# A change to a kernel

A Trainium2 kernel in Tile. Each change is traced through the code before it is run; then its result is given, and at the end why.

## The inputs

From the reference program:

~~~python
D_MODEL = 1024
BATCH = 1
SEQ = 512
DEPTH = 2
D_FF = 2816
NORM_EPS = 1e-6
FFN_RES_WEIGHT = 0.5
D_CONV = D_MODEL
CONV_WIDTH = 31
CONV_LN_EPS = 1e-5
MLA_HEADS = 8
Q_LORA = 512
KV_LORA = 256
QK_NOPE = 128
QK_ROPE = 64
V_HEAD = 128
ROPE_THETA = 10000.0
Q_BLOCK = 128
IN_COLS = 2 * D_CONV + Q_LORA + KV_LORA + QK_ROPE
OUT_COLS = D_CONV + MLA_HEADS * V_HEAD
RWKV_HEAD = 64
RWKV_HEADS = D_MODEL // RWKV_HEAD
DECAY_LORA = 64
AAA_LORA = 64
GATE_LORA = 128
RWKV_GN_EPS = 64e-5
N_SHIFT_MIX = 6
kernel_name = 'hybrid_conv_mla_rwkv7_macaron'
~~~

The reference program's inputs, by name, type and shape:

~~~text
x: float32 [1, 512, 1024]
positions: int32 [1, 512]
ffn_norm: float32 [2, 2, 1024]
ffn_w_gate: float32 [2, 2, 1024, 2816]
ffn_w_up: float32 [2, 2, 1024, 2816]
ffn_w_down: float32 [2, 2, 2816, 1024]
mix_norm_even: float32 [1, 1024]
w_in: float32 [1, 1024, 2880]
conv_w: float32 [1, 31, 1024]
conv_b: float32 [1, 1024]
conv_ln_g: float32 [1, 1024]
conv_ln_b: float32 [1, 1024]
q_norm: float32 [1, 512]
w_uq: float32 [1, 512, 1536]
kv_norm: float32 [1, 256]
w_ukv: float32 [1, 256, 2048]
w_out: float32 [1, 2048, 1024]
mix_norm_odd: float32 [1, 1024]
time_mu: float32 [1, 6, 1024]
w_r: float32 [1, 1024, 1024]
w_k: float32 [1, 1024, 1024]
w_v: float32 [1, 1024, 1024]
w_o: float32 [1, 1024, 1024]
w0: float32 [1, 1024]
w1: float32 [1, 1024, 64]
w2: float32 [1, 64, 1024]
a0: float32 [1, 1024]
a1: float32 [1, 1024, 64]
a2: float32 [1, 64, 1024]
g1: float32 [1, 1024, 128]
g2: float32 [1, 128, 1024]
k_k: float32 [1, 1024]
k_a: float32 [1, 1024]
r_k: float32 [1, 16, 64]
ln_x_g: float32 [1, 1024]
ln_x_b: float32 [1, 1024]
final_norm: float32 [1024]
~~~

## The kernel

This version passes the check below. Parts that the changes do not touch are left out, as marked.

~~~python
from contextlib import ExitStack, contextmanager
from itertools import zip_longest
import numpy as np
import concourse.bass as bass
import concourse.tile as tile
from concourse import mybir
from concourse.masks import make_identity
F32 = mybir.dt.float32
F32R = mybir.dt.float32r
I32 = mybir.dt.int32
AF = mybir.ActivationFunctionType
ALU = mybir.AluOpType
AX = mybir.AxisListType
P = 128
T = 512
D = 1024
KD = D // P
DFF = 2816
NJ = DFF // P
NORM_EPS = 1e-6
C = 64
NC = T // C
RAW, UNIT = 8, 4
DVE_CONV = 2
AHEAD = 3
# ... lines 26 to 33 stand in the diff
class Weights:
    def __init__(self, k, src, nblocks, name):
        self.k, self.src, self.n, self.name = k, src, nblocks, name
        self.q = self.loaded = 0
        self.raws, self.raw, self.hi, self.lo = [], None, None, None
    def load(self):
# ... lines 40 to 43 left out
        self.raws.append(raw)
        self.loaded += m
    def next(self, n=1):
        k, nc, q = self.k, self.k.nc, self.q
        if q % RAW == 0:
            if self.loaded == q:
                self.load()
            self.raw = self.raws.pop(0)
        if q % UNIT == 0:
            m = min(UNIT, self.n - q)
            part = self.raw[:, (q % RAW) * P : (q % RAW + m) * P]
            self.hi = k.wpool.tile([P, UNIT * P], F32R, tag="whi", name=f"{self.name}h{q}", bufs=k.nsplit)
            self.lo = k.wpool.tile([P, UNIT * P], F32R, tag="wlo", name=f"{self.name}l{q}", bufs=k.nsplit)
            nc.scalar.copy(out=self.hi[:, : m * P], in_=part)
            nc.vector.tensor_sub(self.lo[:, : m * P], part, self.hi[:, : m * P].bitcast(F32))
        self.q += n
        s = slice((q % UNIT) * P, (q % UNIT + n) * P)
        return self.hi[:, s], self.lo[:, s]
class Trunk:
    def __init__(self, tc, ctx, vecs):
        self.tc, self.nc = tc, tc.nc
        nc = self.nc
        self.cpool = ctx.enter_context(tc.tile_pool(name="consts", bufs=1))
        self.dram = ctx.enter_context(tc.tile_pool(name="scratch", bufs=1, space=bass.MemoryType.DRAM))
        self.vecs, self.vec = vecs, {}
        self.load_vectors(self.cpool, "norms")
        self.ident = self.cpool.tile([P, P], F32, name="ident")
        make_identity(nc, self.ident)
        self.ones = self.cpool.tile([P, P], F32, name="ones")
        nc.gpsimd.memset(self.ones, 1.0)
        self.mhalf = self.cpool.tile([P, 8], F32, name="mhalf")
        nc.scalar.activation(out=self.mhalf, in_=self.ones[:, 0:8], func=AF.Copy, scale=-0.5)
        self.rest_mu = self.cpool.tile([P, 6 * KD], F32, name="rest_mu")
        nc.vector.tensor_scalar(out=self.rest_mu, in0=self.col("time_mu", 0, 6 * KD), scalar1=-1.0, scalar2=1.0, op0=ALU.mult, op1=ALU.add)
        self.x = [self.cpool.tile([P, T], F32, name=f"x{f}") for f in range(KD)]
        self.n = 0
        self.nraw, self.nsplit = 3, 4
        self.wpool = ctx.enter_context(tc.tile_pool(name="weights", bufs=1))
        self.xpool = ctx.enter_context(tc.tile_pool(name="operands", bufs=1))
    @contextmanager
    def phase(self, name, bufs, banks):
        self.bufs = bufs
        with self.tc.tile_pool(name=name, bufs=1, reuse_waits="tile") as self.apool:
            with self.psum_banks(name, banks):
                yield
    @contextmanager
    def psum_banks(self, name, banks):
        self.banks = banks
        with self.tc.tile_pool(name=name + "_ps", bufs=1, space=bass.MemoryType.PSUM, reuse_waits="tile") as self.ps:
            yield
    def tile(self, name, tag="t", dt=F32, n=T):
        self.n += 1
        if tag == "xs":
            return self.xpool.tile([P, n], dt, tag=tag, name=f"{name}_{self.n}", bufs=16)
        return self.apool.tile([P, n], dt, tag=tag, name=f"{name}_{self.n}", bufs=self.bufs[tag])
    def small(self, name, n=4, dt=F32):
        self.n += 1
        return self.apool.tile([P, n], dt, tag=f"s{n}", name=f"{name}_{self.n}", bufs=self.bufs.get(f"s{n}", 8))
    def psum(self, name, tag="ps"):
        self.n += 1
        return self.ps.tile([P, T], F32, tag=tag, name=f"{name}_{self.n}", bufs=self.banks[tag])
    def col(self, name, k=0, n=1):
        part, c, _ = COLS[name]
# ... lines 107 to 118 left out
    def split(self, src, name, tag):
        hi, lo = self.tile(name + "h", tag, F32R), self.tile(name + "l", tag, F32R)
        self.nc.scalar.copy(out=hi, in_=src)
        self.nc.vector.tensor_sub(lo, src, hi.bitcast(F32))
        return hi, lo
    def sum_squares(self, tiles, tag="t"):
        nc = self.nc
        sqs = []
        for x in tiles:
            sq = self.tile("sq", tag)
            nc.scalar.activation(out=sq, in_=x, func=AF.Square)
            if len(sqs) == 2:
                nc.vector.tensor_add(sqs[0], sqs[0], sqs.pop())
            sqs.append(sq)
        return sqs
    def token_mean(self, addends, count, tag="pt", eps=0.0):
        nc = self.nc
        ps = self.psum("tf", tag)
# ... lines 137 to 147 left out
    def spread_psum(self, r, tag="t", bank="pt"):
# ... lines 149 to 152 left out
        ps = self.psum("bc", bank)
        nc.tensor.matmul(ps, lhsT=self.ones, rhs=dg, start=True, stop=True)
        return ps
    def await_norm(self, gain, last=False):
        self.n += 1
        self.gain, self.last, self.xs = gain, last, []
        self.squares = [self.cpool.tile([P, T], F32, tag="r", name=f"r{self.n}", bufs=2)]
    def finished(self, f):
# ... lines 161 to 163 left out
        if self.last:
            self.xs.append(self.tile("xg", "xs"))
        else:
            self.xs.append((self.tile("xh", "xs", F32R), self.tile("xl", "xs", F32R)))
            hi, lo = self.xs[-1]
            nc.scalar.activation(out=hi, in_=self.x[f], func=AF.Copy, scale=g)
            nc.vector.scalar_tensor_tensor(out=lo, in0=self.x[f], scalar=g, in1=hi.bitcast(F32), op0=ALU.mult, op1=ALU.subtract)
# ... lines 171 to 194 left out
    def dense_group(self, n, w, xs, tag="ps"):
        out = [self.psum("grp", tag) for _ in range(n)]
        for k, x in enumerate(xs):
            for ps in out:
                self.product(ps, w.next(), x, k == 0, k == len(xs) - 1)
        return out
    def ffn_body(self, name, gu, w_down, coming, out):
        nc = self.nc
        xs = self.xs
        dn = Weights(self, w_down, NJ * KD, name + "dn")
        first = self.dense_group(2 * FIRST, gu, xs)
        r, _ = self.norm()
# ... lines 207 to 222 left out
        for f in range(KD):
# ... lines 224 to 229 left out
            if self.last and f == 5:
                half = self.turned(0)
# ... lines 232 to 255 left out
        nc.scalar.copy(out=sw[0:64, :], in_=src[64:128, :])
        nc.scalar.copy(out=sw[64:128, :], in_=src[0:64, :])
# ... lines 258 to 304 left out
        nc.scalar.copy(out=out.rearrange("p (f u) -> p f u", f=2), in_=a.rearrange("p (u f) -> p f u", f=2))
        return out
    def conv_taps(self, c):
        nc = self.nc
        n, row = T // 2, T // 2 + 3
        ps, e = self.psum("cv", "pt"), self.tile("ce", "p")
        out = self.tile("cv", "cv")
        for half in range(2):
# ... lines 313 to 318 left out
            xs = []
# ... lines 320 to 332 left out
    def mixer_body(self, w_in, w_uq, w_uk, w_uv, w_out_attn, w_out_conv, coming):
        nc = self.nc
        scale = (128 + 64) ** -0.5
        xs = self.xs
# ... lines 337 to 340 left out
        def gated(c):
            ps = []
            for tag in ("ps", "sc"):
                ps.append(first.pop(0) if first else self.psum("cag", tag))
                if c > 1 or c == 1 and tag == "sc":
                    self.dense(ps[-1], w, xs)
            t = self.tile("gl")
            nc.vector.tensor_mul(t, ps[1], r)
            nc.scalar.activation(out=t, in_=t, func=AF.Tanh, scale=0.5)
            nc.vector.scalar_tensor_tensor(out=t, in0=t, scalar=1.0, in1=r, op0=ALU.add, op1=ALU.mult)
            return ps[0], t
        hc = []
        for c in range(DVE_CONV):
            pa, t = gated(c)
            hc.append(self.tile("hc", "cy"))
            nc.vector.scalar_tensor_tensor(out=hc[c], in0=pa, scalar=0.5, in1=t, op0=ALU.mult, op1=ALU.mult)
        for i in range(6):
            ps = self.psum("lat")
            self.dense(ps, w, xs)
            z.append(self.tile("z", "cv"))
            nc.scalar.copy(out=z[i], in_=ps)
        ps = self.psum("kpe")
        self.dense(ps, w, xs)
# ... lines 364 to 367 left out
        for par in range(2):
            kpe.append(self.tile("kpe", "a"))
# ... lines 370 to 372 left out
        for c in range(DVE_CONV, KD):
            self.shifted(c, *gated(c))
            if c > DVE_CONV:
                cs.append(self.conv_taps(c - 1))
        cs.append(self.conv_taps(KD - 1))
        conv = self.conv_out([self.conv_direct(c, hc[c]) for c in range(DVE_CONV)] + cs, w_out_conv)
        next(conv)
        wv = Weights(self, w_uv, 16, "wuv")
        v = [[None] * 2 for _ in range(4)]
        for g in range(2):
            wb = [wv.next(4) for _ in range(2)]
            for b in range(4):
                ps = self.psum("v")
# ... lines 386 to 392 left out
                nc.scalar.copy(out=v[b][g], in_=ps)
        wq, wk = Weights(self, w_uq, 12 * 4, "wuq"), Weights(self, w_uk, 16, "wuk")
        def queries(h):
            nonlocal qpe
            if h % 2 == 0:
                ps = self.psum("qpe")
# ... lines 399 to 401 left out
            psq, psk = self.psum("qn"), self.psum("kn")
            self.dense(psq, wq, xq)
            self.dense(psk, wk, xkv)
            qn, kn = self.tile("qn", "xs"), self.tile("kn", "xs")
            nc.scalar.copy(out=qn, in_=psq)
            nc.scalar.copy(out=kn, in_=psk)
            return qn, kn, qpe
        def scores(h, qn, kn, qpe):
            out = []
            for i in range(4):
                n, q = (i + 1) * P, slice(i * P, (i + 1) * P)
                ps = self.psum("sc", "sc")
# ... lines 414 to 417 left out
                nc.vector.tensor_tensor_reduce(out=p[:, :n], in0=ps[:, :n], in1=self.mask[:, T - n :], scale=-scale,
# ... lines 419 to 422 left out
                out.append(p)
            return out
        def values(h, probs):
            po = self.psum("o")
            for i, p in enumerate(probs):
                n, q = (i + 1) * P, slice(i * P, (i + 1) * P)
                pt = self.psum("pt", "pt")
                for b in range(i + 1):
                    nc.tensor.transpose(pt[:, b * P : (b + 1) * P], p[:, b * P : (b + 1) * P], self.ident)
                pT = self.tile("pT")
                nc.scalar.copy(out=pT[:, :n], in_=pt[:, :n])
                for b in range(i + 1):
                    nc.tensor.matmul(po[:, q], lhsT=v[b][h // 4][:, (h % 4) * P : (h % 4 + 1) * P],
                                     rhs=pT[:, b * P : (b + 1) * P], start=(b == 0), stop=(b == i))
            return self.split(po, "o", "xs")
        qpe, os = None, []
        qk = {h: queries(h) for h in range(AHEAD)}
        probs = scores(0, *qk.pop(0))
        for h in range(8):
            if h + AHEAD < 8:
                qk[h + AHEAD] = queries(h + AHEAD)
            after = scores(h + 1, *qk.pop(h + 1)) if h < 7 else None
            os.append(values(h, probs))
            probs = after
            for _ in range(CONV_STEPS.count(h)):
                next(conv)
        for _ in conv:
# ... lines 450 to 452 left out
        self.close(wo, os, MIX_GROUPS, "ps")
    def close(self, w, xs, groups, tag, old=None):
        f = 0
        for n in groups:
            for ps in self.dense_group(n, w, xs, tag):
                self.nc.vector.tensor_add(self.x[f], (old or self.x)[f], ps)
                self.finished(f)
                f += 1
    def conv_out(self, cs, w_out):
# ... lines 462 to 470 left out
        ys = []
        for c, a in enumerate(cs):
            nc.vector.scalar_tensor_tensor(out=a, in0=a, scalar=self.col("conv_ln_g", c), in1=rs, op0=ALU.mult, op1=ALU.mult)
            y, hi, lo = self.tile("cy", "hp", n=T + 6)[:, :T], self.tile("cyh", "cv", F32R), self.tile("cyl", "cy", F32R)
            nc.scalar.activation(out=y.rearrange("p (u f) -> p f u", f=2), in_=a.rearrange("p (f u) -> p f u", f=2), func=AF.Silu,
                                 bias=self.col("conv_ln_b", c))
            nc.vector.tensor_copy(hi, y)
            nc.vector.tensor_sub(lo, y, hi.bitcast(F32))
            ys.append((hi, lo))
        yield
        wo = Weights(self, w_out, KD * KD, "woc")
        for f in range(KD):
            ps = self.psum("wo", "wo")
            self.dense(ps, wo, ys)
            nc.vector.tensor_add(self.x[f], self.x[f], ps)
            yield
    def time_mix(self, src, coming):
        bufs = {"t": 13, "s": 6, "mx": 2, "q": 4, "so0": 2, "so1": 2, "m": 3}
        with self.phase("rwkv", bufs, {"ps": 2, "xy": 4, "pt": 2}):
            self.load_vectors(self.apool, "rwkv")
            self.time_mix_body(src, coming)
    def keep(self, name, dt=F32, n=T):
# ... lines 493 to 499 stand in the diff
            return out
        self.half_w0 = derived("half_w0", self.col("w0", 0, KD), 0.5, 0.0)
        self.half_a0 = derived("half_a0", self.col("a0", 0, KD), 0.5, 0.0)
        self.half_ka = derived("half_ka", self.col("k_a", 0, KD), 0.5, 0.0)
        self.rest_ka = derived("rest_ka", self.col("k_a", 0, KD), -0.5, 1.0)
        self.neg_kk = derived("neg_kk", self.col("k_k", 0, KD), -1.0, 0.0)
        self.resets = self.apool.tile([P, T], F32, tag="resets", name="resets", bufs=1)
# ... lines 507 to 510 left out
        self.pc = self.keep("pc", n=KD * NC).rearrange("p (f c) -> p f c", f=KD)
        self.kbd = self.dram.tile([NC, 2, P, 4, 2, C], F32, name="kbd")
        self.ard = self.dram.tile([NC // 2, 4, P, 2, 2, 2 * C], F32, name="ard")
        self.ebd, self.ud = (self.dram.tile([NC // 2, 2, P, 4, 2 * C], F32, name=n) for n in ("ebd", "ud"))
        self.ld = [self.dram.tile([C, 2, 4, NC, C], F32, name=f"ld{g}") for g in range(2)]
        self.td = [self.dram.tile([P, 32, 32], F32, name=f"td{g}") for g in range(2)]
        self.tnd = [self.dram.tile([64, 32, 32], F32, name=f"tnd{g}") for g in range(2)]
        spill = self.dram.tile([KD, P, T], F32, name="spill")
        for k in range(KD):
            self.nc.sync.dma_start(out=spill[k], in_=self.x[k])
        hid, hg = self.lora_hidden(src["w_lora1"])
        xn = self.x
        w = {n: Weights(self, src[n], m, n) for n, m in
             (("w_r", 64), ("w_k", 64), ("w_v", 64), ("w_o", 64), ("w_g2", 8))}
        high = self.tc.high_priority
        self.yall = self.keep("ys", n=KD * T).rearrange("p (f t) -> p f t", f=KD)
# ... lines 527 to 533 stand in the diff
        nc.vector.tensor_sub(wa[1], raw, wa[0].bitcast(F32))
        vectors = []
        for f in range(KD):
            nc.scalar.copy(out=self.ys[f], in_=next(k))
            with high():
# ... lines 539 to 595 stand in the diff
        self.product(ps, w.next(), hg, True, True)
        if f % 2 == 0:
# ... lines 598 to 604 stand in the diff
            for k in range(KD):
                if len(xs) <= k:
# ... lines 607 to 613 stand in the diff
        nc = self.nc
        hi, lo = (self.tile(n, "xs", F32R) for n in ("xmh", "xml"))
        t = self.tile("mx", "mx")
        nc.scalar.activation(out=t, in_=xn[k], func=AF.Copy, scale=self.rest_mu[:, c : c + 1])
        nc.vector.scalar_tensor_tensor(out=t[:, 1:], in0=xn[k][:, : T - 1], scalar=self.col("time_mu", c), in1=t[:, 1:],
                                       op0=ALU.mult, op1=ALU.add)
        nc.scalar.copy(out=hi, in_=t)
        nc.vector.tensor_sub(lo, t, hi.bitcast(F32))
        return hi, lo
    def decays(self, f, w, hid):
        nc = self.nc
        pw, pa = self.psum("w", "xy"), self.psum("a", "xy")
        for n, (wp, hp) in enumerate(((0, 0), (0, 1), (1, 0))):
            for ps, q in zip((pw, pa), ROWS):
                nc.tensor.matmul(ps, lhsT=w[wp][q], rhs=hid[hp][q], start=n == 0, stop=n == 2)
        k = self.ys[f]
        s, a, gate, nkk = (self.tile(n) for n in ("s", "a", "gate", "nkk"))
# ... lines 631 to 635 left out
        nc.scalar.activation(out=gate, in_=a, func=AF.Identity, scale=self.half_ka[:, f : f + 1], bias=self.rest_ka[:, f : f + 1])
        nc.vector.tensor_mul(k, k, gate)
        nc.scalar.activation(out=gate, in_=nkk, func=AF.Square)
        n = self.small("nk", 8)
        nc.vector.tensor_scalar_max(n, self.head_sums(gate), 1e-24)
        nc.gpsimd.tensor_tensor(out=n, in0=n, in1=self.mhalf, op=ALU.pow)
        return s, a, gate, nkk, n
    def chunk_vectors(self, f, c, a, e, nkk, n):
        nc = self.nc
        g, i = f // 4, f % 4
        pd, be = self.pb[:, f, :T], self.pb[:, f, T:]
        nc.scalar.activation(out=pd, in_=c, func=AF.Exp, scale=-DECAY)
        nc.scalar.activation(out=c, in_=c, func=AF.Exp, scale=DECAY)
        nc.gpsimd.tensor_copy(self.pc[:, f, :], pd[:, C - 1 :: C])
        nc.scalar.copy(out=e.rearrange("p (h v) -> p h v", v=64), in_=n.unsqueeze(2).to_broadcast([P, 8, 64]))
        inv = self.psum("sp", "pt")
        for b in range(4):
            nc.tensor.transpose(inv[:, b * P : (b + 1) * P], e[:, b * P : (b + 1) * P], self.ident)
        nc.vector.tensor_mul(nkk, nkk, inv)
        nc.vector.scalar_tensor_tensor(out=a, in0=a, scalar=1.0, in1=nkk, op0=ALU.add, op1=ALU.mult)
        nc.vector.scalar_tensor_tensor(out=be, in0=a, scalar=-0.5, in1=c, op0=ALU.mult, op1=ALU.mult)
        al, pv = (t.rearrange("p (c t) -> p c t", c=NC) for t in (nkk, pd))
        nc.vector.tensor_mul(al[:, :, 1:], al[:, :, 1:], pv[:, :, : C - 1])
        nc.vector.tensor_mul(c, c, self.ys[f])
        self.by_chunk(self.ard[:, f // 2, :, f % 2, 0], nkk)
        for j in range(2):
            r = ROWS[j]
            self.by_chunk(self.kbd[:, g, r, i, j], c[r])
            self.by_chunk(self.kbd[:, g, r, i, 1 - j], be[r])
        nc.scalar.copy(out=a, in_=self.chunk_products(be, nkk))
        for j in range(2):
            self.nc.sync.dma_start(out=self.ld[g][:, j, i], in_=a[ROWS[1 - j]].rearrange("p (c t) -> p c t", c=NC))
    def receptance(self, f, pr, ro):
        nc = self.nc
        nc.vector.scalar_tensor_tensor(out=self.ys[f], in0=pr, scalar=self.col("r_k", f), in1=self.ys[f], op0=ALU.mult, op1=ALU.mult)
        nc.vector.tensor_mul(ro, pr, self.pb[:, f, :T])
        return ro
    def readout(self, f, ro):
        nc = self.nc
        self.by_chunk(self.ard[:, f // 2, :, f % 2, 1], ro)
        eb = self.tile("eb", "s")
        nc.vector.tensor_mul(eb.rearrange("p (c t) -> p c t", c=NC), self.chunk_products(self.pb[:, f, T:], ro).rearrange("p (c t) -> p c t", c=NC),
                             self.col("mask", C, C).unsqueeze(1).to_broadcast([P, NC, C]))
        self.by_chunk(self.ebd[:, f // 4, :, f % 4], eb)
    def by_chunk(self, out, t):
        self.nc.sync.dma_start(out=out.rearrange("c p t -> p c t"), in_=t.rearrange("p (c t) -> p c t", c=out.shape[0]))
    def chunk_products(self, a, b):
        ps = self.psum("ab")
        for c in range(NC):
            t = slice(c * C, c * C + C)
            for j in range(2):
                self.nc.tensor.matmul(ps[ROWS[1 - j], t], lhsT=a[ROWS[j], t], rhs=b[ROWS[j], t], start=True, stop=True)
        return ps
    def solve(self, g):
        nc = self.nc
        lt = self.tile("ls", "q", n=1024).rearrange("p (s t) -> p s t", s=32)
        tt = self.tile("ts", "q", n=1024).rearrange("p (s t) -> p s t", s=32)
        for h in range(2):
            s = slice(32 * h, 32 * h + 32)
            self.nc.sync.dma_start(out=lt[64 * h : 64 * h + 64], in_=self.ld[g][s, :, :, :, s].rearrange("s j i c t -> (j i c) s t"))
        nc.gpsimd.memset(tt, 0.0)
        nc.gpsimd.memset(tt.rearrange("p s t -> p (s t)")[:, ::33], 1.0)
        for j in range(31):
            shape = [P, j + 1, 31 - j]
# ... lines 700 to 706 stand in the diff
            tn = self.tile("tn", f"so{g}", n=256).rearrange("p (t s) -> p t s", s=32)
            nc.scalar.copy(out=tn[0:64], in_=tt[0:64, :, t].rearrange("p s t -> p t s"))
            self.nc.sync.dma_start(out=self.tnd[g][:, t], in_=tn[0:64])
    def merge(self, g):
        nc = self.nc
        us = [self.tile("u", "q", n=2 * T).rearrange("p (x t) -> p x t", t=C) for _ in range(2)]
        for n, u in enumerate(us):
            nc.gpsimd.memset(u, 0.0)
            for j in range(2):
                for h in range(2):
                    s, x = slice(32 * h, 32 * h + 32), 64 * h + 32 * j + 16 * n
                    self.nc.sync.dma_start(out=u[ROWS[1 - j]][s, :, s], in_=self.td[g][x : x + 16].rearrange("x s t -> s x t"))
        lq, tq, uq, zq = (self.tile(n).rearrange("p (x t) -> p x t", t=32) for n in ("lq", "tq", "uq", "zq"))
        for n in range(4):
            q, x = slice(32 * n, 32 * n + 32), slice(16 * n, 16 * n + 16)
            self.nc.sync.dma_start(out=lq[q], in_=self.ld[g][0:32].rearrange("s j i c t -> s (j i c) t")[:, x, 32:64])
            self.nc.sync.dma_start(out=tq[q], in_=self.tnd[g][x].rearrange("x t s -> t x s"))
            self.nc.sync.dma_start(out=uq[q], in_=self.td[g][64 + 16 * n : 80 + 16 * n].rearrange("x s t -> s x t"))
        ps = self.psum("z")
        for x in range(16):
            for n in range(4):
                q = slice(32 * n, 32 * n + 32)
                nc.tensor.matmul(ps[q, 32 * x : 32 * x + 32], lhsT=lq[q, x], rhs=tq[q, x], start=True, stop=True)
        nc.scalar.copy(out=zq.rearrange("p x t -> p (x t)"), in_=ps)
        for n in range(4):
            q, j = slice(32 * n, 32 * n + 32), n // 2
            rows = slice(64 - 64 * j, 96 - 64 * j)
            ps = self.psum("u", "pt")
            for x in range(16):
                nc.tensor.matmul(ps[rows, 32 * x : 32 * x + 32], lhsT=zq[q, x], rhs=uq[q, x], start=True, stop=True)
            nc.scalar.copy(out=us[n % 2][rows, :, 32:64], in_=ps[rows].rearrange("p (x t) -> p x t", t=32))
        for i in range(4):
            self.by_chunk(self.ud[:, g, :, i], us[i // 2][:, NC * (i % 2) : NC * (i % 2) + NC].rearrange("p c t -> p (c t)"))
    def values(self, f, pv):
        nc = self.nc
        uv = self.uv[:, f]
        for j in range(2):
            nc.gpsimd.memset(uv[ROWS[1 - j], :, j], 0.0)
        vf = self.tile("vf")
        nc.scalar.copy(out=vf, in_=pv)
        ps = self.psum("vt")
        for c in range(NC):
            for j in range(2):
                h = slice(64 * j, 64 * j + 64)
                nc.tensor.matmul(ps[h, c * 64 : c * 64 + 64], lhsT=vf[:, c * C : c * C + C], rhs=self.col("center", 64 * j, 64),
                                 start=True, stop=True)
        for j in range(2):
            h = slice(64 * j, 64 * j + 64)
            nc.scalar.copy(out=uv[h, :, j], in_=ps[h].rearrange("p (c v) -> p c v", c=NC))
        ps = self.psum("bo", "pt")
        nc.tensor.matmul(ps, lhsT=self.col("same", 0, P), rhs=self.ys[f], start=True, stop=True)
        y = self.ys[f]
        nc.vector.tensor_mul(y, vf, ps)
    def head_sums(self, x):
        ps = self.psum("hs")
# ... lines 762 to 765 left out
    def lora_hidden(self, w_lora):
# ... lines 767 to 770 left out
        hs = [self.psum("hl", t) for t in ("xy", "xy", "ps", "ps")]
        for k in range(KD):
            w = raw[k // 4][:, (k % 4) * 256 : (k % 4 + 1) * 256]
            for shift in range(2):
                wm = self.wpool.tile([P, UNIT * P], F32R, tag=("whi", "wlo")[shift], name=f"wm{k}{shift}", bufs=self.nsplit)
                wh, wl = wm[:, :256], wm[:, 256:]
                for i, cols in ((1, slice(0, 64)), (4, slice(64, P)), (5, slice(P, 256))):
# ... lines 778 to 782 left out
                for n in range(2):
                    q = slice(P * n, P * n + P)
                    self.product(hs[2 * n + shift], (wh[:, q], wl[:, q]), self.xs[k], k == 0, k == KD - 1)
            if k == 2:
                r, _ = self.norm()
        xn = self.x
        for k in range(KD):
            nc.vector.scalar_tensor_tensor(out=xn[k], in0=self.x[k], scalar=self.col("mix_norm_odd", k), in1=r, op0=ALU.mult, op1=ALU.mult)
        t = self.tile("hid")
        hid, gate = ([self.keep(n + p, F32R) for p in "hl"] for n in ("hid", "hg"))
        def combine(t, cur, prev):
            before = self.tile("hp")
            nc.vector.tensor_mul(t, cur, r)
            nc.vector.tensor_mul(before, prev, r)
            nc.vector.tensor_add(t[:, 1:], t[:, 1:], before[:, : T - 1])
        combine(t, *hs[:2])
        nc.scalar.activation(out=t[0:64], in_=t[0:64], func=AF.Tanh)
        nc.scalar.copy(out=hid[0], in_=t)
        nc.vector.tensor_sub(hid[1], t, hid[0].bitcast(F32))
        t = self.tile("hg")
# ... lines 803 to 805 left out
        nc.scalar.copy(out=gate[0], in_=t)
        nc.vector.tensor_sub(gate[1], t, gate[0].bitcast(F32))
        return hid, gate
    def turned(self, h):
        ps = [self.psum("xt", "ps" if h == 0 or b < 3 else "pt") for b in range(4)]
        for i in range(4):
            for b in range(4):
                self.nc.tensor.transpose(ps[b][:, i * P : (i + 1) * P], self.xs[4 * h + i][:, b * P : (b + 1) * P], self.ident)
        return ps
    def final(self, out, ps):
# ... lines 816 to 818 left out
        for i, p in enumerate(ps):
            h, b = i // 4, i % 4
            y = self.tile("y")
            if i % 2:
                nc.scalar.activation(out=y, in_=p, func=AF.Copy, scale=r[:, b : b + 1])
            else:
# ... lines 825 to 836 stand in the diff
                  for n, (t, m) in enumerate(tags)]
        for s in states:
            for j in range(2):
                self.nc.gpsimd.memset(s[ROWS[j], :, 1 - j], 0.0)
        return states
    def place(self, name, p, b):
        return self.k.tile(name, "t" if (p, b) == (0, 0) else "xs")
    def load(self, p, b):
        ar = [self.place("ar", p, b).rearrange("p (i j t) -> p i j t", i=2, j=2) for _ in range(2)]
# ... lines 846 to 853 left out
    def half(t, r=slice(0, P)):
        return t[r, 0:256].rearrange("p (i v) -> p i v", i=4)
    def before(self, c, b):
        k, nc = self.k, self.nc
        lo, hi = ROWS
# ... lines 859 to 863 left out
        now = slice(C * (c % 2), C * (c % 2) + C)
        ps = k.psum("bt")
        for i in range(4):
            nc.tensor.transpose(ps[:, i * P : i * P + P], kb[:, i].rearrange("p j t -> p (j t)"), k.ident)
        bt = k.tile("bt")
        nc.scalar.copy(out=bt, in_=ps)
        ps = k.psum("G")
        for i, j, r, x in self.pairs:
            nc.tensor.matmul(ps[r, P * i : P * i + P], lhsT=kb[r, i, j], rhs=ar[i // 2][r, i % 2, :, now], start=True, stop=True)
        m = self.half(k.tile("m", "m", n=256))
        ps = ps.rearrange("p (i t) -> p i t", i=4)
        def mask(r, part):
            return k.col("mask", C * part, C)[r].unsqueeze(1).to_broadcast([r.stop - r.start, 4, C])
        nc.vector.tensor_mul(m, ps[:, :, 0:C], mask(slice(0, P), 0))
        for j in range(2):
            nc.scalar.copy(out=kb[ROWS[1 - j], :, j], in_=eb[ROWS[1 - j], :, now])
            nc.vector.tensor_mul(kb[ROWS[j], :, j], ps[ROWS[j], :, C:], mask(ROWS[j], 1))
        xy = k.psum("xy", "xy")
        for i in range(4):
            nc.tensor.matmul(xy[lo, P * i : P * i + P], lhsT=m[:, i], rhs=k.uv[:, 4 * b + i, c].rearrange("p j v -> p (j v)"),
                             start=i == 0, stop=False, skip_group_check=True)
        nc.tensor.matmul(xy[hi, 0:2], lhsT=m[:, 0], rhs=k.zero, start=True, stop=False, skip_group_check=True)
        self.ready[c, b] = [a[:, :, :, now] for a in ar], kb, bt, xy
    def chain(self, c, b, ar, kb, bt, xy):
        k, nc, half = self.k, self.nc, self.half
        lo, hi = ROWS
# ... lines 890 to 896 left out
        old, new = (self.states[b][(c + n) % 2] for n in range(2))
        fs = slice(4 * b, 4 * b + 4)
        xp = k.tile("xp")
        xv = xy.rearrange("p (i j v) -> p i j v", i=4, j=2)
        if c:
            for i in range(4):
                for j in range(2):
                    nc.tensor.matmul(xy[ROWS[j], P * i : P * i + P], lhsT=ar[i // 2][:, i % 2, j],
                                     rhs=old[:, i].rearrange("p j v -> p (j v)"), start=False, stop=False, skip_group_check=True)
        for j in range(2):
            nc.scalar.copy(out=half(xp, ROWS[1 - j]), in_=xv[lo, :, j])
        yield
        tx = k.psum("tx", "pt")
        for i, j, r, x in self.pairs:
            nc.tensor.matmul(tx[x, 64 * i : 64 * i + 64], lhsT=u[x, i], rhs=xp[x, 64 * i : 64 * i + 64], start=True, stop=True)
        for j in range(2):
# ... lines 913 to 930 stand in the diff
        nc.scalar.copy(out=y[ROWS[c % 2]], in_=xy[hi])
    def group_norm(self, b):
        k, nc, y = self.k, self.nc, self.y[b]
        sq, n = k.tile("ysq"), k.small("gn", 8)
        nc.scalar.activation(out=sq, in_=y, func=AF.Square)
        nc.vector.tensor_reduce(out=n, in_=sq.rearrange("p (h v) -> p h v", h=8), axis=AX.X, op=ALU.add)
# ... lines 937 to 939 left out
        nc.vector.tensor_mul(yh, yh, n.unsqueeze(2).to_broadcast([P, 8, 64]))
        self.normed[b] = y
    def turn(self, p, b):
        k, nc, y = self.k, self.nc, self.normed[b]
        yt = k.psum("yt", "pt")
# ... lines 945 to 947 left out
        fs, ts = slice(4 * b, 4 * b + 4), slice(p * P, p * P + P)
        for i in range(2):
            nc.vector.tensor_mul(g[:, 2 * i : 2 * i + 2], yt[:, 2 * i : 2 * i + 2], k.gate[2 * b + i][:, :, ts])
        nc.vector.tensor_add(k.yall[:, fs, ts], k.yall[:, fs, ts], g)
    def step(self, *now):
        for c, b in now:
            if c + 1 < NC:
                self.before(c + 1, b)
        for _ in zip_longest(*(self.chain(c, b, *self.ready.pop((c, b))) for c, b in now)):
            pass
        for c, b in now:
            if c % 2 == 0 and c:
                self.turn(c // 2 - 1, b)
            if c % 2:
# ... lines 962 to 976 stand in the diff
        k.await_norm("ffn_norm00")
        k.ffn("ffn00", ins["gu00"], ins["dn00"], ("mix_norm_even",), ins["x"])
        k.mixer(ins["positions"], *(ins[n] for n in ("w_in", "w_uq", "w_uk", "w_uv", "w_out_attn", "w_out_conv")), ("ffn_norm01",))
        k.ffn("ffn01", ins["gu01"], ins["dn01"], ("ffn_norm10",))
        k.ffn("ffn10", ins["gu10"], ins["dn10"], ("mix_norm_odd",))
        k.time_mix(ins, ("ffn_norm11",))
        k.ffn("ffn11", ins["gu11"], ins["dn11"], ("final_norm", True), out=out)
COLS = {}
# ... lines 985 to 991 left out
def _col_layout():
    n = 0
    for part, names in PARTS.items():
# ... lines 995 to 998 left out
        PARTS[part] = slice(start, n)
    return n
NCOLS = _col_layout()
def pack_vectors(inp):
# ... lines 1003 to 1006 left out
    def channels(name, a):
        put(name, np.asarray(a).reshape(-1, P).T)
# ... lines 1009 to 1017 left out
    put("conv_w", np.asarray(inp["conv_w"][0]).T.reshape(KD, P, 31)[:DVE_CONV].transpose(1, 0, 2).reshape(P, -1))
    put("conv_d", np.asarray(inp["conv_b"][0]).reshape(KD, P).T[:, :DVE_CONV])
    i = np.arange(P)
    put("diag", i[:, None] // 8 == np.arange(16)[None, :])
    put("conv_b", np.asarray(inp["conv_b"][0]).reshape(2 * KD, 64).T.repeat(2, 0))
# ... lines 1023 to 1038 left out
def pack_blocks(blocks):
    out = np.zeros((-(-len(blocks) // 16), P, 2048), np.float32)
    for q, b in enumerate(blocks):
        out[q // 16, :, (q % 16) * P : (q % 16 + 1) * P] = b
    return out
def grouped(outputs, nk, *sizes):
    n = 0
    while n < len(outputs):
        size, *sizes = sizes or [1]
        yield from ((k, o) for k in range(nk) for o in outputs[n : n + size])
        n += size
def pack_weights(inp):
    def block(w, k, c):
        return w[k * P : (k + 1) * P, c * P : (c + 1) * P]
    out = {}
    for l in range(2):
        for i in range(2):
            g, u, d = (np.asarray(inp[n][l, i]) for n in ("ffn_w_gate", "ffn_w_up", "ffn_w_down"))
            gu = [(w, j) for j in range(NJ) for w in (g, u)]
            out[f"gu{l}{i}"] = pack_blocks([block(w, k, j) for k, (w, j) in grouped(gu, KD, 2 * FIRST)])
            out[f"dn{l}{i}"] = pack_blocks([block(d, j, f) for f in range(KD) for j in range(NJ)])
    w = np.asarray(inp["w_in"][0])
    half = np.arange(32)
    kpe = 2816 + np.concatenate([half, half, 32 + half, 32 + half])
# ... lines 1063 to 1065 left out
    out["w_in"] = pack_blocks([w[k * P : (k + 1) * P][:, c] for k, c in grouped(cols, KD, 3)])
    w = np.asarray(inp["w_uq"][0])
    cols = []
    for pair in range(4):
        a, b = 2 * pair * 192, (2 * pair + 1) * 192
        cols.append(np.concatenate([a + 128 + half, b + 128 + half, a + 160 + half, b + 160 + half]))
        cols += [a + np.arange(P), b + np.arange(P)]
    out["w_uq"] = pack_blocks([w[k * P : (k + 1) * P][:, c] for c in cols for k in range(4)])
    w = np.asarray(inp["w_ukv"][0])
    out["w_uk"] = pack_blocks([block(w, k, 2 * h) for h in range(8) for k in range(2)])
    out["w_uv"] = pack_blocks([block(w, k, 2 * (4 * g + h) + 1) for g in range(2) for k in range(2) for h in range(4)])
    w = np.asarray(inp["w_out"][0])
    out["w_out_attn"] = pack_blocks([block(w, 8 + k, f) for k, f in grouped(list(range(KD)), KD, *MIX_GROUPS)])
    out["w_out_conv"] = pack_blocks([block(w, k, f) for f in range(KD) for k in range(KD)])
    for n in ("w_r", "w_k", "w_v"):
# ... lines 1081 to 1087 stand in the diff
    out["w_wa"] = np.ascontiguousarray(w)
    w = np.asarray(inp["g2"][0])
    out["w_g2"] = pack_blocks([block(w, 0, f) for f in range(KD)])
    return out
def kernel(**inputs):
    import concourse.bacc as bacc
# ... lines 1094 to 1098 left out
    arrays["x"] = np.ascontiguousarray(inp["x"][0].T.reshape(KD, P, T).transpose(1, 0, 2))
    nc = bacc.Bacc("TRN2", target_bir_lowering=False, num_devices=1)
    ins = {k: nc.dram_tensor(k, a.shape, mybir.dt.from_np(a.dtype), kind="ExternalInput").ap() for k, a in arrays.items()}
    out = nc.dram_tensor("out", (T, D), F32, kind="ExternalOutput").ap()
# ... lines 1103 to 1105 left out
    return np.ascontiguousarray(r.results[0]["out"]).reshape(1, T, D)
~~~

## The check

Each version is built for the chip and then run in the instruction-level simulator with its race detector on. The run must end, and the outputs must be finite and agree with the reference within bounds. A version can fail by a data race, a semaphore race, a deadlock, NaN or inf, wrong values, a read of memory that it has not written, or a refusal by the build. The simulator fills memory that was never written with NaN and refuses most reads of bytes that still belong to an earlier tile. Tile gives a tile its slot at its first write; tiles of one tag take their slots in the order in which the code first writes them, while other ready work may be reordered; a deadlock over slots is found when the kernel is built. The race detector takes semaphore waits and drains, with what follows from them, as order. Queue order serves between TensorE's matmuls and transposes, except in the row-tile case below; on another engine it does not order a compute instruction's write after an earlier compute instruction's read, whatever the distance. It also counts as data races, when nothing orders them, two engines on one PSUM bank and 32-partition quadrant, reads included; two matmuls from different row tiles of one tiling mode into one bank and quadrant; and two Pool instructions in which different Q7 cores both read or both write the same 16 partitions, the cores being counted from each operand's start partition. A wait on an engine's compute instruction covers its earlier compute instructions. Most reads of SBUF or PSUM bytes last written under another tensor's name are refused, padding included.

## Change 1, to the kernel above

~~~diff
--- before.py
+++ after.py
@@ -26,8 +26,7 @@
 CONV_STEPS = 0, 1, 1, 2, 3, 4, 5, 6
 FIRST = 2
 MIX_GROUPS = 1, 1, 1, 1, 1, 3
-RWKV_GROUPS = 4, 4
-LAG = 3
+RWKV_GROUPS = 3, 1, 1, 3
 PROJ_GROUPS = {"w_k": (2, 2, 2, 2), "w_r": (2, 2, 2, 2), "w_v": (2, 2, 2, 2)}
 DECAY = float(np.exp(-0.5))
 ROWS = slice(0, 64), slice(64, P)
@@ -493,7 +492,6 @@
         return self.apool.tile([P, n], dt, tag=name, name=name, bufs=1)
     def time_mix_body(self, src, coming):
         nc = self.nc
-        self.background = []
         def derived(name, src, mul, add):
             out = self.keep(name, n=src.shape[1])
             nc.vector.tensor_scalar(out=out, in0=src, scalar1=mul, scalar2=add, op0=ALU.mult, op1=ALU.add)
@@ -527,7 +525,7 @@
         self.ys = [self.yall[:, f] for f in range(KD)]
         uv = self.keep("uv", n=KD * 2 * T).rearrange("p (f t) -> p f t", f=KD)
         self.pb, self.uv = uv, uv.rearrange("p f (c j v) -> p f c j v", c=NC, j=2)
-        k, r, v = (self.project(xn, m, w[n], PROJ_GROUPS[n], pace) for m, n, pace in ((2, "w_k", 2), (0, "w_r", 2), (3, "w_v", 1)))
+        k, r, v = (self.project(xn, m, w[n], PROJ_GROUPS[n]) for m, n in ((2, "w_k"), (0, "w_r"), (3, "w_v")))
         raw, *wa = (self.tile("wa", "q", dt, n=KD * P) for dt in (F32, F32R, F32R))
         self.nc.sync.dma_start(out=raw, in_=src["w_wa"])
         nc.scalar.copy(out=wa[0], in_=raw)
@@ -539,57 +537,43 @@
                 vectors.append(self.decays(f, [t[:, f * P : (f + 1) * P] for t in wa], hid))
                 if f:
                     self.chunk_vectors(f - 1, *vectors[f - 1])
-            if f == 4:
-                self.background.append(self.solve(0))
-        with high():
-            self.chunk_vectors(7, *vectors[7])
+            if f in (0, 4):
+                self.solve(f // 4)
+        self.gate = [None] * 4
+        chains = Chains(self)
         for f in range(KD):
-            ps = next(r)
+            ps = next(v)
             with high():
-                self.readout(f, self.receptance(f, ps, self.tile("ro", "s")))
-        self.background.append(self.solve(1))
-        self.gate = [None] * 4
-        chains = Chains(self, w["w_o"])
-        for f in range(0, KD, 2):
-            vs = [next(v), next(v)]
-            with high():
-                if f > 3:
-                    chains.step((f // 2 - 2, 0))
-                for n in range(2):
-                    self.values(f + n, vs[n])
-                if f == 0:
-                    self.merge(0)
-            if f == 2:
-                with high():
+                self.values(f, ps)
+                if f in (3, 5):
+                    self.merge(f // 5)
+                if f == 6:
                     chains.before(0, 0)
-                for n in range(4):
-                    self.gated(n, hg, w["w_g2"])
-        self.advance(99)
-        with high():
-            self.merge(1)
+        for f in range(4):
+            self.gated(f, hg, w["w_g2"])
+        chains.before(0, 1)
         for f in range(4, KD):
             self.gated(f, hg, w["w_g2"])
-        with high():
-            chains.step((2, 0))
-            chains.before(0, 1)
         for c in range(NC):
-            with high():
-                chains.step(*((n, b) for n, b in ((c + LAG, 0), (c, 1)) if n < NC))
+            chains.step((c, 0), *((c - 1, 1) for _ in range(c > 0)))
             if c == 1:
                 for k in range(KD):
                     self.nc.sync.dma_start(out=self.x[k], in_=spill[k])
-            if c == NC - 1 - LAG:
-                chains.first_half()
-            if c >= NC - 1 - LAG:
-                chains.partial()
+            if c == NC - 2:
+                gated = [self.split_early(f) for f in range(4)]
+        with high():
+            for f in range(4):
+                self.split_late(f, *gated[f])
+        chains.step((NC - 1, 1))
+        gated += [self.split(self.ys[f], "yo", "xs") for f in range(4, KD)]
         self.await_norm(*coming)
-        self.close(w["w_o"], chains.second_half(), RWKV_GROUPS, "xy")
-    def advance(self, n):
-        while n and self.background:
-            if next(self.background[0], None):
-                n -= 1
-            else:
-                self.background.pop(0)
+        self.close(w["w_o"], gated, RWKV_GROUPS, "xy")
+    def split_early(self, f):
+        return self.split_late(f, self.tile("yoh", "xs", F32R), self.tile("yol", "xs", F32R), slice(0, T - P))
+    def split_late(self, f, hi, lo, ts=slice(T - P, T)):
+        self.nc.scalar.copy(out=hi[:, ts], in_=self.ys[f][:, ts])
+        self.nc.vector.tensor_sub(lo[:, ts], self.ys[f][:, ts], hi[:, ts].bitcast(F32))
+        return hi, lo
     def gated(self, f, hg, w):
         nc = self.nc
         ps = self.psum("g2", "xy")
@@ -598,7 +582,7 @@
             self.gate[f // 2] = self.tile("gate", "q", n=2 * T).rearrange("p (f t) -> p f t", f=2)
         nc.scalar.activation(out=self.gate[f // 2][:, f % 2], in_=ps, func=AF.Copy, scale=self.col("ln_x_g", f))
         nc.vector.scalar_tensor_tensor(out=self.ys[f], in0=self.ys[f], scalar=self.col("ln_x_b", f), in1=ps, op0=ALU.add, op1=ALU.mult)
-    def project(self, xn, m, w, groups, pace):
+    def project(self, xn, m, w, groups):
         xs = []
         for n in groups:
             out = [self.psum("pr", "xy") for _ in range(n)]
@@ -607,7 +591,6 @@
                     xs.append(self.mix_tile(xn, m, k))
                 for ps in out:
                     self.product(ps, w.next(), xs[k], k == 0, k == KD - 1)
-                self.advance(pace)
             yield from out
     def mix_tile(self, xn, i, k):
         c = KD * i + k
@@ -700,7 +683,6 @@
             o = self.tile("so", f"so{g}", n=256)[:, : (j + 1) * (31 - j)].rearrange("p (s t) -> p s t", s=j + 1)
             nc.vector.tensor_mul(o, lt[:, j : j + 1, j + 1 :].to_broadcast(shape), tt[:, : j + 1, j : j + 1].to_broadcast(shape))
             nc.vector.tensor_add(tt[:, : j + 1, j + 1 :], tt[:, : j + 1, j + 1 :], o)
-            yield True
         self.nc.sync.dma_start(out=self.td[g], in_=tt)
         for h in range(4):
             t = slice(8 * h, 8 * h + 8)
@@ -825,12 +807,11 @@
                 nc.vector.tensor_scalar_mul(y, p, r[:, b : b + 1])
             nc.sync.dma_start(out=out[b * P : (b + 1) * P, h * T : (h + 1) * T], in_=y)
 class Chains:
-    def __init__(self, k, w):
-        self.k, self.nc, self.w = k, k.nc, w
+    def __init__(self, k):
+        self.k, self.nc = k, k.nc
         self.pairs = [(i, j, ROWS[j], ROWS[1 - j]) for i in range(4) for j in range(2)]
         self.loaded, self.inverse = [None, None], [None, None]
         self.ready, self.y, self.normed = {}, [None, None], [None, None]
-        self.f = 0
     def start(self, b):
         tags = (("mx", 2), ("mx", 2)) if b == 0 else (("hidh", 1), ("hidl", 1))
         states = [self.k.apool.tile([P, T], F32, tag=t, name=f"state{b}{n}", bufs=m).rearrange("p (i j v) -> p i j v", i=4, j=2)
@@ -913,18 +894,19 @@
             x = ROWS[1 - j]
             nc.scalar.copy(out=k.uv[x, fs, c, j], in_=half(tx, x))
         yield
-        ds = k.psum("ds", "pt")
-        for i, j, r, x in self.pairs:
-            nc.tensor.matmul(ds[r, 64 * i : 64 * i + 64], lhsT=bt[:, P * i + 64 * j : P * i + 64 * j + 64], rhs=k.uv[:, 4 * b + i, c, j],
-                             start=True, stop=True)
-        for j in range(2):
-            r, s = ROWS[j], new[ROWS[j], :, j]
-            inc = half(ds, r)
-            if c:
-                nc.vector.tensor_add(s, inc, old[r, :, j])
-                inc = s
-            nc.vector.tensor_mul(s, inc, k.pc[r, fs, c : c + 1].to_broadcast([64, 4, 64]))
-        yield
+        if c < NC - 1:
+            ds = k.psum("ds", "pt")
+            for i, j, r, x in self.pairs:
+                nc.tensor.matmul(ds[r, 64 * i : 64 * i + 64], lhsT=bt[:, P * i + 64 * j : P * i + 64 * j + 64], rhs=k.uv[:, 4 * b + i, c, j],
+                                 start=True, stop=True)
+            for j in range(2):
+                r, s = ROWS[j], new[ROWS[j], :, j]
+                inc = half(ds, r)
+                if c:
+                    nc.vector.tensor_add(s, inc, old[r, :, j])
+                    inc = s
+                nc.vector.tensor_mul(s, inc, k.pc[r, fs, c : c + 1].to_broadcast([64, 4, 64]))
+            yield
         for i, j, r, x in self.pairs:
             nc.tensor.matmul(xv[hi, i, j], lhsT=kb[:, i, j], rhs=k.uv[:, 4 * b + i, c, j], start=False, stop=True,
                              skip_group_check=True)
@@ -962,15 +944,6 @@
                 self.group_norm(b)
             if c == NC - 1:
                 self.turn(c // 2, b)
-    def first_half(self):
-        self.operands = [self.k.split(self.k.ys[f], "yo", "xs") for f in range(4)]
-    def partial(self):
-        for ps in self.k.dense_group(2, self.w, self.operands, "xy"):
-            x = self.k.x[self.f]
-            self.nc.vector.tensor_add(x, x, ps)
-            self.f += 1
-    def second_half(self):
-        return [self.k.split(self.k.ys[f], "yo", "xs") for f in range(4, KD)]
 def trunk(tc, ins, out):
     with ExitStack() as ctx:
         k = Trunk(tc, ctx, ins["vecs"])
@@ -1081,7 +1054,7 @@
         w = np.asarray(inp[n][0])
         out[n] = pack_blocks([block(w, k, c) for k, c in grouped(list(range(KD)), KD, *PROJ_GROUPS[n])])
     w = np.asarray(inp["w_o"][0])
-    out["w_o"] = pack_blocks([block(w, 4 * h + k, f) for h in range(2) for k, f in grouped(list(range(KD)), 4, *((2, 2, 2, 2), RWKV_GROUPS)[h])])
+    out["w_o"] = pack_blocks([block(w, k, f) for k, f in grouped(list(range(KD)), KD, *RWKV_GROUPS)])
     w = np.concatenate([np.asarray(inp[n][0]) for n in ("w1", "a1", "g1")], 1)
     out["w_lora1"] = np.ascontiguousarray(w.reshape(2, 4, P, 256).transpose(2, 0, 1, 3).reshape(P, 2, 1024))
     w = np.concatenate([np.asarray(inp[n][0]) for n in ("w2", "a2")], 0)
~~~

### Trace

1. The hunks, in order.
 - Constants: `RWKV_GROUPS` becomes (3, 1, 1, 3), `LAG` goes.
 - `time_mix_body` start: `self.background` goes.
 - `project`: the `pace` argument goes; `k, r, v` are still three generators.
 - Main body: `solve(f // 4)` at f 0 and 4; the next loop takes `next(v)`; merges at f 3 and 5; `before(0, 0)` at f 6; gates; a lag of one chunk between b = 0 and b = 1; `split_early`/`split_late`; one `close` over eight operands. `chunk_vectors(7, ...)`, the `next(r)` loop with `receptance` and `readout`, and `advance` are removed. Buffers: `ld`, `kbd`, `ard`, `ebd`, `td`, `tnd`, `uv`/`pb`, tags "q", "xs", "s", banks "xy", "pt", "ps".
 - `solve`: `yield True` goes.
 - `Chains`: `w` and `f` go.
 - `chain`: the `ds` block is guarded by `c < NC - 1`.
 - `first_half`, `partial`, `second_half` go.
 - `pack_weights`: new order of `w_o` blocks.

2. `RWKV_GROUPS` sums to 3+1+1+3 = 8 = KD. `dense_group(n, ...)` consumes blocks k-outer, output-inner, over 8 operands. `grouped(list(range(KD)), KD, 3, 1, 1, 3)` yields the same order, so packing matches consumption. UNIT crossings are harmless, because each `w.next()` takes one block. The largest group needs 3 "xy" banks of 4. This closes.

3. Does `solve` without `yield` still execute? With `yield True` removed and no other `yield` in the printed body, it is a plain function, so the call `self.solve(f // 4)` traces its instructions at once. The position of the call therefore fixes what it reads.

4. What has been written to `self.ld[0]` when `solve(0)` is traced? The enclosing loop is:
 `for f in range(KD): nc.scalar.copy(out=self.ys[f], in_=next(k))`, then `vectors.append(self.decays(...))`, then `if f: self.chunk_vectors(f - 1, ...)`, then `if f in (0, 4): self.solve(f // 4)`.
 First trip, f = 0: `decays(0)` runs, `if f:` is false, so no `chunk_vectors` has been traced. `solve(0)` follows and issues `self.nc.sync.dma_start(out=lt[...], in_=self.ld[g][s, :, :, :, s]...)` with g = 0, over all j, i and c.
 The printed writer of `ld` is in `chunk_vectors`: `dma_start(out=self.ld[g][:, j, i], in_=a[...])`, with g = f // 4 and i = f % 4. For `ld[0]` those writes come at loop trips f = 1, 2, 3, 4, all after the read in the traced order.
 Dependencies go by traced order, so the later writes become writes after this read. They cannot supply it.

5. Could an omitted line fill `ld[0]` first? `ld` is created by `self.dram.tile([C, 2, 4, NC, C], ...)`, and the lines from there to the loop are printed, apart from lines inside the methods called, such as `lora_hidden` and `decays`. `decays` has five unprinted lines that set up s, a and nkk; `lora_hidden` works on its own hidden operands. Nothing printed writes `ld` there, and the values it holds need `chunk_products(be, nkk)`, which exists only in `chunk_vectors`. The bytes are unwritten at the read.

6. Middle trip, f = 4: `chunk_vectors(3)` has been traced, then `solve(1)` reads `ld[1]`. Its writers are chunk vectors 4 to 7, of which none has run. The same finding holds for the second group.

7. Last trip, f = 7: `chunk_vectors(6, ...)` is the last such call, since `chunk_vectors(7, *vectors[7])` was deleted and no added line replaces it. So `kbd[:, 1, :, 3, ...]`, `ard[:, 3, :, 1, 0]`, `pc[:, 7]` and `ld[1][:, :, 3]` have no writer in the printed code. In `chain`, `k.pc[r, fs, c : c + 1]` for b = 1 covers `pc[:, 7]`, an SBUF read with no writer.

8. Does the receptance survive elsewhere? `r` is assigned from `project` and never advanced; `next(r)` is gone. `receptance` and `readout` have no remaining caller among the printed lines. `ebd` and the `ard[..., 1]` half then have no printed writer. `before` uses `ar[i // 2][r, i % 2, :, now]` and `eb`, whose loads stand in left-out lines. Even with every read defined, the output would lack r.

9. Do `values` and `pb` conflict? `self.pb, self.uv` share `uv`: `values(f)` clears `uv[:, f]`, which destroys `pb[:, f]`. The last use of `pb` had been in `readout`, now absent, and `chunk_vectors(f)` for f ≤ 6 precedes in traced order. Tile orders the overwrite, so no race opens here.

10. Slots of tag "q" (4 buffers): `raw` and two `wa` tiles take three; `lt` takes the fourth; `tt` needs `raw` released, whose readers are the copy and the subtract before the loop. `solve(0)` then proceeds without a wait on anything traced after it. For `solve(1)`, `lt` and `tt` of group 0 are finished earlier, or else `wa` ends with `decays(7)`, which does not depend on `solve(1)`. No slot cycle is visible.

11. `split_early` allocates 8 "xs" tiles at c = 6, and the final `split` adds 8 more: 16, equal to `bufs=16`. The `place` tiles in "xs" come before the final `split` and must drain before it has all its slots. `split_late` writes columns 384 to 511 of the same tiles after `step((7, 0), (6, 1))`; columns 0 to 383 of b = 0 have been turned by then. ScalarE and VectorE operands are SBUF, and legal.

12. The `c < NC - 1` guard drops the last state update. At c = 7, `new` would be read only by c = 8, so nothing loses a source. With (c, 0) beside (7, 1), `zip_longest` tolerates the generators' unequal lengths.

13. Forecast. The fault met first is certain on every schedule: the load of `lt` in `solve(0)` reads `ld[0]` before any of its writers is traced, and `solve(1)`, `pc` and the missing readout repeat the pattern. The unwritten bytes of `ld[0]` hold NaN fill. The likeliest report is a read of unwritten memory; a NaN report or a build refusal over the same tile are the nearest alternatives.

Verdict before the run: it reads memory that it has not written, or goes out of bounds (chance of passing: 3 in 100).

### Result

The version produced NaN or inf.

~~~text
NonfiniteError: ld0_11303 has 65536 nan elements, 100%
~~~

## Trying a fix

Step 4 found it: `ld0` is `self.ld[0]`, and 65536 = 32·2·4·8·32 is one load of `lt` in `solve(0)`, all NaN. Steps 7 and 8 name the siblings. The repair restores `chunk_vectors(7, ...)` and the readout loop, with both solves inside that loop.

~~~diff
--- before.py
+++ after.py
@@ -538,4 +538,10 @@
                 if f:
                     self.chunk_vectors(f - 1, *vectors[f - 1])
+        with high():
+            self.chunk_vectors(7, *vectors[7])
+        for f in range(KD):
+            ps = next(r)
+            with high():
+                self.readout(f, self.receptance(f, ps, self.tile("ro", "s")))
             if f in (0, 4):
                 self.solve(f // 4)
~~~

All eight `chunk_vectors` calls now precede both solves, and each `readout(f)` precedes the `values(f)` that overwrites `pb[:, f]`. The "xy" count peaks at four in the chains, equal to its banks. The risk is tag "t": the left-out loads of `(0, 0)` stay live beside four `bt` tiles with the shorter lag, and 13 slots may be tight. The printed counts leave a little room, so a pass is likely. Chance of passing: 84 in 100.

The patched version passed the check.

The run confirms that the restored lines close the fault. It does not test them one by one, and the patched version was not run on a chip. The patch cures: each `solve` now follows the writers of its scratch, and the receptance is computed again. It gives up `solve` inside the loop over `next(k)`. `solve(0)` could also stand right after `chunk_vectors(3)`. The try's worry about tag "t", and its judgement that the counts leave a little room, rested on left-out loads.

## Why change 1 failed

Outside a run-time loop, a read of memory that Tile tracks gets only what was written before it in traced order; a later write becomes a write after that read and cannot supply it. The order is Tile's, which tracks dependencies in traced order; the NaN comes from the check's fill. Before the change, `solve(0)` was queued at f = 4, after chunk vector 3, and `solve(1)` after chunk vector 7. A chip would be harmed too (not run): `solve` would invert scratch bytes that hold none of its products.

The trace in hindsight. The cause was right, but the forecast kind was not: it called for a read of unwritten memory, and the run reported NaN. Step 4 decided it.

Step 13 is false in "The likeliest report is a read of unwritten memory": the report was a `NonfiniteError`. The same step kept NaN only as a near alternative, along with "a build refusal", and the result rules out the refusal.

Steps 6, 7 and 8 named further faults: `solve(1)` too early, chunk vector 7 missing, and the readout missing. The patched version has none of them. Steps 5 and 8 touched left-out lines, but the printed writers carried the finding. The failing version was built and ran, and a deadlock over slots is found at the build, so the run agrees with step 10 that there is no slot cycle.

Step 12 is false in "With (c, 0) beside (7, 1)": the loop pairs `(c, 0)` with `(c - 1, 1)`, so the generators of unequal length are those of (7, 0) and (6, 1), and (7, 1) is stepped alone. This had no part in the failure.

To carry over. When a change deletes statements between two loops, check which loop the following indented lines now belong to. For each call that the change moves or adds, list the writers of the memory it reads, DRAM scratch and SBUF tiles alike, and confirm that those it needs are still there and are traced first.
